# A change to a kernel

A Trainium2 kernel in Tile. Each change is traced through the code before it is run; then its result is given, and at the end why.

## The reference

~~~python
import numpy as np
def setup_inputs():
    B, N = 8, 2176
    return {
        "a": np.random.randn(B, N, N).astype(np.float32),
        "b": np.random.randn(B, N, N).astype(np.float32),
    }
def reference(a, b):
    prod = np.matmul(a, b)
    traces = np.diagonal(prod, axis1=1, axis2=2).sum(axis=-1)
    return traces.astype(np.float32)
import numpy as _np_drawn
_drawn = setup_inputs
def setup_inputs():
    _np_drawn.random.seed(228853995)
    return _drawn()
~~~

## The kernel

This version passes the check below.

~~~python
from contextlib import ExitStack
import concourse.bass as bass
import concourse.tile as tile
from concourse import mybir
from concourse._compat import with_exitstack
class Counted:
    def __init__(self, nc, name):
        self.sem, self.count = nc.alloc_semaphore(name), 0
    def by(self, ins, n=1):
        ins.then_inc(self.sem, n)
        self.count += n
        return self.count
@with_exitstack
def kernel_body(
    ctx: ExitStack,
    tc: tile.TileContext,
    a: bass.AP,
    b: bass.AP,
    out: bass.AP,
):
    nc = tc.nc
    P = 128
    BATCH, N, N2 = a.shape
    assert N == N2 and N % P == 0
    NT = N // P
    SIX, FIVE = 6, 5
    TWICE = 2 * SIX
    assert TWICE + FIVE == NT
    LAST = BATCH - 1
    bf16 = mybir.dt.bfloat16
    f32 = mybir.dt.float32
    MUL, ADD = mybir.AluOpType.mult, mybir.AluOpType.add
    SLOTS = 3
    HALF = 8 * P
    const = ctx.enter_context(tc.tile_pool(name="const", bufs=1))
    big = ctx.enter_context(tc.tile_pool(name="big", bufs=1))
    psum = ctx.enter_context(tc.tile_pool(name="psum", bufs=1, space=bass.MemoryType.PSUM))
    at = big.tile([P, NT, N], bf16, tag="at")
    a_six = big.tile([P, TWICE, N], bf16, tag="a_six")
    b_six = big.tile([P, TWICE, N], bf16, tag="b_six")
    five = big.tile([P, FIVE, N], bf16, tag="five")
    identity32 = const.tile([P, P], f32, tag="identity32")
    identity16 = const.tile([P, P], bf16, tag="identity16")
    ones = const.tile([P, 1], f32, tag="ones")
    sums = const.tile([P, 2 * LAST], f32, tag="sums")
    late = const.tile([P, 8], f32, tag="late")
    diagonal = const.tile([P, P], bf16, tag="diagonal")
    result = const.tile([P, BATCH], f32, tag="result")
    slots = [psum.tile([P, 8, P], f32, tag=f"aT{k}", name=f"aT{k}") for k in range(SLOTS)]
    trace_ps = psum.tile([P, P], f32, tag="trace")
    total = psum.tile([1, 2 * LAST + 1], f32, tag="total")
    groups = [(0, SIX), (SIX * P, SIX), (TWICE * P, FIVE)]
    def tiles_of(rows, start, m):
        words = rows.bitcast(f32)
        dst = at[:, :, start:start + P * m].rearrange("q v (p r) -> q v p r", r=m)
        pairs, singles = [], []
        for first, bm in groups:
            v = first // P
            if bm % 2 == 0:
                for t in range(bm // 2):
                    pairs.append((v + 2 * t, first // 2 + t, bm // 2))
            else:
                singles += [(v + r, first + r, bm) for r in range(bm)]
        for v, c0, step in pairs:
            yield (
                [(f32, r, words[:, r, c0:c0 + step * (P - 1) + 1:step]) for r in range(m)],
                dst[:, v:v + 2, :, :],
                lambda ps: ps[:, 0:m, :].bitcast(bf16).rearrange("q r (p s) -> q s p r", s=2),
            )
        each = 16 // m
        for at0 in range(0, len(singles), each):
            some = singles[at0:at0 + each]
            yield (
                [
                    (bf16, n * m + r, rows[:, r, c0:c0 + step * (P - 1) + 1:step])
                    for n, (_, c0, step) in enumerate(some) for r in range(m)
                ],
                dst[:, some[0][0]:some[0][0] + len(some), :, :],
                lambda ps, k=len(some): ps.bitcast(bf16).rearrange("q a b -> q (a b)")[
                    :, 0:k * m * P
                ].rearrange("q (n r p) -> q n p r", r=m, p=P),
            )
    six_tiles = [
        t for g in range(2)
        for t in tiles_of(a_six[:, g * SIX:(g + 1) * SIX, :], g * SIX * P, SIX)
    ]
    five_tiles = list(tiles_of(five, TWICE * P, FIVE))
    tiles = five_tiles + six_tiles
    EACH, HEAD = len(tiles), len(five_tiles)
    SECOND = HEAD + len(six_tiles) // 2
    on_vector = [n for n in range(EACH) if n % 4 == 3]
    on_scalar = [n for n in range(EACH) if n % 4 != 3]
    def flat(t):
        return t.rearrange("p r k -> p (r k)")
    def six(src):
        return src[0:TWICE * P, :].rearrange("(g p r) k -> p g (r k)", g=2, r=SIX)
    def rows_of(src, start, m, r0, r1):
        return src[start:start + P * m, :].rearrange("(p r) k -> p (r k)", r=m)[:, r0 * N:r1 * N]
    by_twos = "p (g r) k -> p g (r k)"
    def last_b(v):
        if v < TWICE:
            return b_six[:, v, :]
        return five[:, v - TWICE, :]
    class Piece:
        def __init__(self, v0, v1, lo=0, hi=N):
            self.v0, self.v1, self.lo, self.hi = v0, v1, lo, hi
            t, base = (b_six, 0) if v0 < TWICE else (five, TWICE)
            start, m = next((s, m) for s, m in groups if s <= v0 * P < s + m * P)
            r0, r1 = v0 - start // P, v1 - start // P
            assert r1 <= m and (v1 - v0 == 1 or (lo, hi) == (0, N))
            self.dst = flat(t[:, v0 - base:v1 - base, :])[:, lo:hi + (v1 - v0 - 1) * N]
            src = b[LAST, start:start + P * m, :].rearrange("(p r) k -> p (r k)", r=m)
            self.src = src[:, r0 * N + lo:(r1 - 1) * N + hi]
    pieces = [
        Piece(0, 6), Piece(6, 10), Piece(10, 12), Piece(12, 14), Piece(14, 15), Piece(15, 16),
        Piece(16, 17, 6 * P, N), Piece(16, 17, 2 * P, 6 * P), Piece(16, 17, 0, 2 * P),
    ]
    shares = [
        (0, N, 0), (0, N, 0), (0, 0, 7), (0, 0, 6), (0, N, 0), (HALF, N, 2),
        (6 * P, 11 * P, 0), (0, 0, 0), (0, 0, 0),
    ]
    with tc.tile_critical(no_gpsimd_drain=True) as section:
        def counted(name):
            return Counted(nc, name)
        first_row = counted("first_row")
        d_a6, d_a5, d_b6, d_b5 = (counted(f"load_{x}") for x in ("a6", "a5", "b6", "b5"))
        d_half = [counted(f"half{g}") for g in range(2)]
        d_late = [counted(f"late{n}") for n in range(len(pieces))]
        zeros, ready, cast = counted("zeros"), counted("ready"), counted("cast")
        moved, made = nc.alloc_semaphore("moved"), nc.alloc_semaphore("made")
        free = [nc.alloc_semaphore(f"free{k}") for k in range(SLOTS)]
        scalar_done, vector_done = counted("scalar_done"), counted("vector_done")
        product, early, added = counted("product"), counted("early"), counted("added")
        parts, summed, resulted = counted("parts"), counted("summed"), counted("resulted")
        stored, idle = counted("stored"), nc.alloc_semaphore("idle")
        sp = nc.sync
        words = flat(b_six[:, 0:2, :].bitcast(f32))
        first_row.by(sp.dma_start(out=words, in_=rows_of(a[0], TWICE * P, FIVE, 0, 1)), 16)
        gp = nc.gpsimd
        arrivals = []
        def fetch(count, dst, src, opens=0):
            reached = count.by(gp.dma_start(out=dst, in_=src), 16)
            if opens:
                arrivals.append((count.sem, reached, opens))
        for n in range(BATCH):
            if n == 0:
                fetch(d_a5, flat(five[:, 1:FIVE, :]), rows_of(a[0], TWICE * P, FIVE, 1, FIVE), 1)
            else:
                gp.wait_ge(product.sem, 2 * n - 1)
                fetch(d_a5, flat(five), rows_of(a[n], TWICE * P, FIVE, 0, FIVE), 1)
                gp.wait_ge(made, EACH * n)
            if n < LAST:
                fetch(d_a6, a_six.rearrange(by_twos, g=2), six(a[n]), 2)
            else:
                for g in range(2):
                    fetch(
                        d_half[g], flat(a_six[:, g * SIX:(g + 1) * SIX, :]),
                        rows_of(a[n], g * SIX * P, SIX, 0, SIX), 1,
                    )
            if n == 0:
                gp.wait_ge(zeros.sem, 2)
                for t in (identity32, identity16):
                    ready.by(gp.affine_select(
                        out=t, in_=t, compare_op=mybir.AluOpType.not_equal, fill=1.0, base=0,
                        pattern=[[-1, P]], channel_multiplier=1,
                    ))
            if n < LAST:
                gp.wait_ge(made, EACH * n + HEAD)
                fetch(d_b5, flat(five), rows_of(b[n], TWICE * P, FIVE, 0, FIVE))
                if n == 0:
                    gp.wait_ge(cast.sem, 2)
                else:
                    gp.wait_ge(product.sem, 2 * n)
                fetch(d_b6, b_six.rearrange(by_twos, g=2), six(b[n]))
                continue
            gp.wait_ge(product.sem, 2 * n)
            for k, piece in enumerate(pieces):
                if piece.v0 == TWICE:
                    gp.wait_ge(made, EACH * n + HEAD)
                fetch(d_late[k], piece.dst, piece.src)
        for _ in range(20):
            gp.sem_inc(idle)
        gp.drain()
        sp.wait_ge(cast.sem, 2)
        for sem, reached, opens in arrivals:
            sp.wait_ge(sem, reached)
            sp.sem_inc(moved, opens)
        pe = nc.tensor
        pe.wait_ge(ready.sem, 3)
        for k in range(SLOTS):
            pe.sem_inc(free[k])
        with pe.Fori(0, BATCH):
            for n, (moves, _, _) in enumerate(tiles):
                if n in (0, HEAD, SECOND):
                    pe.wait_ge(moved, 1).then_inc(moved, -1)
                ps = slots[n % SLOTS]
                pe.wait_ge(free[n % SLOTS], 1).then_inc(free[n % SLOTS], -1)
                for dtype, place, src in moves:
                    if dtype == f32:
                        last = pe.transpose(ps[:, place, :], src, identity32)
                    else:
                        ps16 = ps.bitcast(bf16).rearrange("q a b -> q (a b)")
                        last = pe.transpose(ps16[:, place * P:(place + 1) * P], src, identity16)
                last.then_inc(made, 1)
        pe.wait_ge(product.sem, 2 * LAST)
        early.by(pe.matmul(total[:, 0:2 * LAST], ones, sums, start=True, stop=True))
        pe.wait_ge(scalar_done.sem, BATCH)
        pe.wait_ge(vector_done.sem, BATCH)
        work = []
        for k, (piece, (lo, hi, more)) in enumerate(zip(pieces, shares)):
            mine = []
            for v in range(piece.v0, piece.v1):
                row = last_b(v)
                for c in range(piece.lo, piece.hi, P):
                    if not lo <= c < hi:
                        mine.append((k, at[:, v, c:c + P], row[:, c:c + P]))
            work += mine
            if more:
                x = at[:, piece.v1 - 1, :]
                work += [(k, x[:, 0:P], x[:, 0:4 * P])] * more
        waited, real = -1, [w for w in work if w[2].shape[-1] == P]
        for w in work:
            k, x, y = w
            if k != waited:
                pe.wait_ge(d_late[k].sem, 16)
                waited = k
            if y.shape[-1] == P:
                ins = pe.matmul(trace_ps, x, y, start=w is real[0], stop=w is real[-1])
            else:
                pe.matmul(slots[0][:, 0:4, :], x, y, start=True, stop=True)
        added.by(ins)
        middle = N // 2
        act = nc.scalar
        act.wait_ge(first_row.sem, 16)
        cast.by(act.copy(out=five[:, 0, :middle], in_=words[:, :middle]))
        for n in range(BATCH):
            for t in on_scalar:
                _, dst, view = tiles[t]
                if t == on_scalar[0] and n:
                    act.wait_ge(product.sem, 2 * n)
                act.wait_ge(made, EACH * n + t + 1)
                ins = act.copy(out=dst, in_=view(slots[t % SLOTS]))
                if t != on_scalar[-1]:
                    ins.then_inc(free[t % SLOTS], 1)
                else:
                    scalar_done.by(ins)
        dve = nc.vector
        ready.by(dve.memset(ones, 1.0))
        for t in (identity32, identity16):
            zeros.by(dve.memset(t, 0.0))
        dve.wait_ge(first_row.sem, 16)
        cast.by(dve.tensor_copy(out=five[:, 0, middle:], in_=words[:, middle:]))
        def multiply_reduce(x, y, acc, out=None):
            return dve.tensor_tensor_reduce(
                out=x if out is None else out, in0=x, in1=y, scale=1.0, scalar=0.0,
                op0=MUL, op1=ADD, accum_out=acc,
            )
        for n in range(BATCH):
            for t in on_vector:
                _, dst, view = tiles[t]
                if t == on_vector[0] and n:
                    dve.wait_ge(product.sem, 2 * n)
                dve.wait_ge(made, EACH * n + t + 1)
                ins = dve.tensor_copy(out=dst, in_=view(slots[t % SLOTS]))
                if t != on_vector[-1]:
                    ins.then_inc(free[t % SLOTS], 1)
                else:
                    vector_done.by(ins)
            dve.wait_ge(vector_done.sem, n + 1).then_inc(free[on_vector[-1] % SLOTS], 1)
            dve.wait_ge(scalar_done.sem, n + 1).then_inc(free[on_scalar[-1] % SLOTS], 1)
            if n == LAST:
                continue
            for k, (load, t, v0) in enumerate(((d_b5, five, TWICE), (d_b6, b_six, 0))):
                dve.wait_ge(load.sem, 16 * (n + 1))
                product.by(multiply_reduce(
                    flat(at[:, v0:v0 + t.shape[1], :]), flat(t), sums[:, 2 * n + k:2 * n + k + 1],
                ))
        dve.wait_ge(early.sem, 1)
        dve.reduce_sum(
            out=result[:1, 0:LAST],
            in_=total[:, 0:2 * LAST].rearrange("o (b n) -> o b n", n=2),
            axis=mybir.AxisListType.X,
        )
        cols = 0
        for k, (piece, (lo, hi, _)) in enumerate(zip(pieces, shares)):
            if hi > lo:
                dve.wait_ge(d_late[k].sem, 16)
                t, base = (b_six, 0) if piece.v0 < TWICE else (five, TWICE)
                if piece.v1 - piece.v0 > 1:
                    x = flat(at[:, piece.v0:piece.v1, :])
                    y = flat(t[:, piece.v0 - base:piece.v1 - base, :])
                else:
                    x, y = at[:, piece.v0, lo:hi], last_b(piece.v0)[:, lo:hi]
                parts.by(multiply_reduce(x, y, late[:, cols:cols + 1]))
                cols += 1
        dve.wait_ge(added.sem, 1)
        parts.by(multiply_reduce(identity32, trace_ps, late[:, cols:cols + 1], out=diagonal))
        cols += 1
        for c in range(cols):
            pe.wait_ge(parts.sem, c + 1)
            ins = pe.matmul(
                total[:, 2 * LAST:], ones, late[:, c:c + 1], start=c == 0, stop=c == cols - 1,
            )
        summed.by(ins)
        dve.wait_ge(summed.sem, 1)
        resulted.by(dve.tensor_copy(out=result[:1, LAST:], in_=total[:, 2 * LAST:]))
        sp.wait_ge(resulted.sem, 1)
        stored.by(sp.dma_start(
            out=out.rearrange("(a b) -> a b", a=1), in_=result[:1, :],
        ), 16)
    landed = gp.to_reg(16)
    awaited = gp.wait_ge(stored.sem, landed).then_inc(stored.sem, 1)
    tc.add_manual_dep(
        awaited.ins, section.name,
        mybir.DependencyInfo(mybir.DependencyClass.NoSync, mybir.DependencyReason.DATA),
    )
_INS = ['a', 'b']
_OUTS = [((8,), 'float32')]
def kernel(**inputs):
    import numpy as _np
    import concourse.bacc as _bacc
    import concourse.tile as _tile
    from concourse import mybir as _mybir
    from concourse.bass_utils import run_bass_kernel_spmd as _run
    nc = _bacc.Bacc("TRN2", target_bir_lowering=False, num_devices=1)
    arrays, args = {}, []
    for name in _INS:
        a = _np.ascontiguousarray(inputs[name])
        if a.dtype.kind in "iu":
            a = a.astype(_np.int64)
        arrays[f"in_{name}_dram"] = a
        args.append(nc.dram_tensor(f"in_{name}_dram", a.shape, _mybir.dt.from_np(a.dtype), kind="ExternalInput").ap())
    for i, (shape, dtype) in enumerate(_OUTS):
        dt = _mybir.dt.from_np(_np.dtype(dtype))
        args.append(nc.dram_tensor(f"out_{i}_dram", shape, dt, kind="ExternalOutput").ap())
    with _tile.TileContext(nc) as tc:
        kernel_body(tc, *args)
    r = _run(nc, [arrays], core_ids=[0])
    got = tuple(r.results[0][f"out_{i}_dram"] for i in range(len(_OUTS)))
    return got[0]
~~~

## The check

Each version is built for the chip and then run in the instruction-level simulator with its race detector on. The run must end, and the outputs must be finite and agree with the reference within bounds. A version can fail by a data race, a semaphore race, a deadlock, NaN or inf, wrong values, a read of memory that it has not written, or a refusal by the build. The simulator fills memory that was never written with NaN and refuses most reads of bytes that still belong to an earlier tile. Tile gives a tile its slot at its first write; tiles of one tag take their slots in the order in which the code first writes them, while other ready work may be reordered; a deadlock over slots is found when the kernel is built.

## Change 1, to the kernel above

~~~diff
--- before.py
+++ after.py
@@ -32,6 +32,7 @@
     MUL, ADD = mybir.AluOpType.mult, mybir.AluOpType.add
     SLOTS = 3
     HALF = 8 * P
+    UNEVEN, EDGE = LAST - 1, 6 * P
     const = ctx.enter_context(tc.tile_pool(name="const", bufs=1))
     big = ctx.enter_context(tc.tile_pool(name="big", bufs=1))
     psum = ctx.enter_context(tc.tile_pool(name="psum", bufs=1, space=bass.MemoryType.PSUM))
@@ -44,6 +45,7 @@
     ones = const.tile([P, 1], f32, tag="ones")
     sums = const.tile([P, 2 * LAST], f32, tag="sums")
     late = const.tile([P, 8], f32, tag="late")
+    spare = const.tile([P, 16 * 7], f32, tag="spare")
     diagonal = const.tile([P, P], bf16, tag="diagonal")
     result = const.tile([P, BATCH], f32, tag="result")
     slots = [psum.tile([P, 8, P], f32, tag=f"aT{k}", name=f"aT{k}") for k in range(SLOTS)]
@@ -125,6 +127,7 @@
         first_row = counted("first_row")
         d_a6, d_a5, d_b6, d_b5 = (counted(f"load_{x}") for x in ("a6", "a5", "b6", "b5"))
         d_half = [counted(f"half{g}") for g in range(2)]
+        d_edge, d_spare = counted("edge"), counted("spare")
         d_late = [counted(f"late{n}") for n in range(len(pieces))]
         zeros, ready, cast = counted("zeros"), counted("ready"), counted("cast")
         moved, made = nc.alloc_semaphore("moved"), nc.alloc_semaphore("made")
@@ -142,6 +145,16 @@
             reached = count.by(gp.dma_start(out=dst, in_=src), 16)
             if opens:
                 arrivals.append((count.sem, reached, opens))
+        def load_uneven(src):
+            rows = src[TWICE * P:, :].rearrange("(p r) k -> p (r k)", r=FIVE)
+            whole, dst = FIVE * N - EDGE, flat(five)
+            fetch(d_b5, dst[:, :whole], rows[:, :whole])
+            start = 0
+            for partitions in (8, 108, 12):
+                end = start + partitions
+                fetch(d_edge, dst[start:end, whole:], rows[start:end, whole:])
+                start = end
+            assert start == P
         for n in range(BATCH):
             if n == 0:
                 fetch(d_a5, flat(five[:, 1:FIVE, :]), rows_of(a[0], TWICE * P, FIVE, 1, FIVE), 1)
@@ -166,7 +179,10 @@
                     ))
             if n < LAST:
                 gp.wait_ge(made, EACH * n + HEAD)
-                fetch(d_b5, flat(five), rows_of(b[n], TWICE * P, FIVE, 0, FIVE))
+                if n == UNEVEN:
+                    load_uneven(b[n])
+                else:
+                    fetch(d_b5, flat(five), rows_of(b[n], TWICE * P, FIVE, 0, FIVE))
                 if n == 0:
                     gp.wait_ge(cast.sem, 2)
                 else:
@@ -182,9 +198,15 @@
             gp.sem_inc(idle)
         gp.drain()
         sp.wait_ge(cast.sem, 2)
-        for sem, reached, opens in arrivals:
+        for k, (sem, reached, opens) in enumerate(arrivals):
             sp.wait_ge(sem, reached)
             sp.sem_inc(moved, opens)
+            if k == 4:
+                for n in (5, 6, 7):
+                    d_spare.by(sp.dma_start(
+                        out=spare[0:n, 0:16 * n], in_=a[2, 0:n, 0:16 * n]
+                    ), 16)
+        sp.wait_ge(d_spare.sem, d_spare.count)
         pe = nc.tensor
         pe.wait_ge(ready.sem, 3)
         for k in range(SLOTS):
@@ -272,6 +294,8 @@
                 continue
             for k, (load, t, v0) in enumerate(((d_b5, five, TWICE), (d_b6, b_six, 0))):
                 dve.wait_ge(load.sem, 16 * (n + 1))
+                if n == UNEVEN and load is d_b5:
+                    dve.wait_ge(d_edge.sem, d_edge.count)
                 product.by(multiply_reduce(
                     flat(at[:, v0:v0 + t.shape[1], :]), flat(t), sums[:, 2 * n + k:2 * n + k + 1],
                 ))
~~~

### Trace

1. The diff, hunk by hunk.
 - `UNEVEN, EDGE = LAST - 1, 6 * P`: constants 6 and 768.
 - `spare`: a new [128, 112] f32 tile in pool `const`, 448 bytes per partition.
 - `d_edge`, `d_spare`: two new counted semaphores.
 - `load_uneven`: splits one load of `five` into a body on `d_b5` and three edge pieces on `d_edge`.
 - The b-load site: at n = 6 it calls `load_uneven(b[n])`, otherwise the old fetch.
 - The SP loop: `enumerate`; at k == 4 three DMAs write `spare`, counted on `d_spare`; after the loop there is one wait for the full count.
 - The vector engine: at n = 6 an extra wait on `d_edge` before the `five` product.

2. Space. `at` takes 17·2176·2 = 73984 bytes, `a_six` and `b_six` 52224 each, `five` 21760, for 200192 in all. The constants add about 1.2 KB and `spare` 448. The total is near 201.8 KB, against roughly 208 KiB (212992 bytes) usable. There is no space refusal.

3. Shapes in `load_uneven`. `src` is b[6], [2176, 2176]. `src[1536:, :]` has 640 rows, and r = 5 gives [128, 10880]. `whole` = 10880 − 768 = 10112. The body writes `flat(five)[:, :10112]`. The edge pieces write columns 10112..10879 on partitions 0..7, 8..115 and 116..127, and the assert sees start = 128. The four regions are disjoint and cover all of `five`. They cast f32 to bf16 and are issued from GpSimd, which is where a casting DMA belongs.

4. Are bytes of `five` overwritten too early at n = 6? Before the call stands `gp.wait_ge(made, EACH * n + HEAD)`, so the transposes of the five-row tiles of a[6] have completed. All four fetches follow that wait on the same queue. The write-after-read is ordered.

5. Is `d_b5` still consistent? It receives one 16 per trip: 96 after n = 5, then 112 from the body at n = 6. The vector engine waits for 16·7 = 112. The count agrees.

6. Could the wait on `d_edge` pass early? Three DMAs in flight share it, which makes intermediate values meaningless. The only wait uses `d_edge.count`. The GpSimd section is emitted earlier in Python, so that count is already 48. All three DMAs together add exactly 48, so the wait passes only when every engine of each has reported. The product then reads a complete `five`.

7. The next writer of `five` is the a5 fetch at n = 7, behind `gp.wait_ge(product.sem, 13)`. The 13th product is trip 6's `five` product, which itself waited for 112 and 48. Reuse is ordered, and the edge pieces are covered too.

8. `fetch` for the edge pieces passes no `opens`, so `arrivals` does not grow because of them. The list is a5, a6 for n = 0 (k = 0, 1), n = 1 (k = 2, 3), n = 2 (k = 4, 5), and so on, ending with a5 and two halves for n = 7: 17 entries. k == 4 is reached once, after `moved` has been incremented for a[2]'s five rows. The inner `n` shadows nothing used afterwards, since later loops set it anew.

9. Can SP hang? The three DMAs do not block the queue on anything. The remaining arrivals are waited in the old order. The final `sp.wait_ge(d_spare.sem, 48)` depends only on those three DMAs. With 5, 6 and 7 partitions, the sequencer supplies the remaining 11, 10 and 9 increments, so each DMA still gives 16. There is no deadlock, and the only value waited for is the full sum.

10. Operands of the new SP DMAs: f32 DRAM to f32 SBUF, no cast, `a[2, 0:n, 0:16 * n]` within bounds, destination `spare[0:n, 0:16 * n]` at most [7, 112], which fits. They are legal for SP. The source is only read.

11. Do the three destinations overlap? n = 5 writes partitions 0..4, columns 0..79. n = 6 writes partitions 0..5, columns 0..95. n = 7 writes partitions 0..6, columns 0..111. The region [0:5, 0:80] is written by all three, and [0:6, 0:96] by the second and third.

12. What orders those writes? Between `sp.dma_start` calls of the inner loop there is no `wait_ge`; the only wait on `d_spare` comes after all arrivals. The next arrival waits concern `d_a6` and later loads, after all three have been issued. So the second is issued while the first may still be in flight.

13. Could the shared SP queue order them? The Trainium skill's DMA page states that two DMAs through the same engine are not ordered: descriptors start in order, but a later one may finish its write before an earlier one, and nothing orders DMAs across the 16 engines. Here the transfers spread over 5, 6 and 7 engines. For these writes only a completion semaphore gives order, and none stands between them.

14. Is the overlap harmless because all three copy the same source origin? The values written to a shared byte are equal, and `spare` is never read, so the output stays right. A race detector works on accesses, however, and these are write against write on the same SBUF bytes with no ordering edge. The equality of the data does not supply one.

15. Remaining places. The late loads, `total`, `trace_ps` and the final sums are untouched. `result` is stored after the extra SP wait, which delays nothing needed elsewhere. The tail's `stored` wait is unchanged.

16. Weighing. The uneven load, which looks riskier, is closed by the waits for 112 and 48 and by `gp.wait_ge(product.sem, 2 * n - 1)`. The three overlapping writes into `spare` have no wait between them, on every schedule, and are met in trip 2, before the uneven load. The forecast is a data race there. What speaks for a pass is only the chance that the detector takes one issuing queue's writes as ordered, which the printed lines do not show.

Verdict before the run: it fails with a data race (chance of passing: 30 in 100).

### Result

The version failed with a data race.

~~~text
RaceCondition: Single-core race (core 0)
WRITE(spare_73) without proper synchronization with prior op WRITE(spare_73) that updates spare to 16, but this WRITE only waited on spare >= 0. Both are SDMA packets (numbered per (queue, engine) ring, over the whole run, in the order their producers registered them): prior is packets on HWDGE queue of SP (qSPDynamicHW) engines 0,1,2,3,4 (#1 on engine 0); current is packets on HWDGE queue of SP (qSPDynamicHW) engines 0,1,2,3,4,5 (#2 on engine 0): same ring (engine 0), but no packet from #1 up to (not including) #2 carries DMB or WB, and a bit on the later packet itself orders nothing before i [cut]
Prior Instruction I-196 :  SP DMACopy out=[dt.float32@spare_73_set:[[112, 5], [1, 80]]] in=[dt.float32@in_a_dram_set+9469952:[[2176, 5], [1, 80]]] queue=qSPDynamicHW mode=Copy oob_is_err=True cce_op=AluOpType.bypass single_packet=False ant_dge_precooked=True  update:S[spare]+=16
Current Instruction I-197 :  SP DMACopy out=[dt.float32@spare_73_set:[[112, 6], [1, 96]]] in=[dt.float32@in_a_dram_set+9469952:[[2176, 6], [1, 96]]] queue=qSPDynamicHW mode=Copy oob_is_err=True cce_op=AluOpType.bypass single_packet=False ant_dge_precooked=True  update:S[spare]+=16
~~~

## Trying a fix

Step 12 found it: `I-196` writes 5 partitions of 80 columns and `I-197` writes 6 of 96, both counted on `spare`, and the second waited only for `spare >= 0`. Each full completion must be awaited before the next write is issued.

~~~diff
--- before.py
+++ after.py
@@ -207,4 +207,5 @@
                         out=spare[0:n, 0:16 * n], in_=a[2, 0:n, 0:16 * n]
                     ), 16)
+                    sp.wait_ge(d_spare.sem, d_spare.count)
         sp.wait_ge(d_spare.sem, d_spare.count)
         pe = nc.tensor
~~~

The waits for 16, 32 and 48 stand after the three DMAs, so each overlapping write is issued only after the earlier ones have landed. They depend on nothing but those DMAs, so `moved` is delayed without a deadlock. No space is added, and the last wait merely repeats 48. A fault hidden in the uneven load remains possible, but its four regions are disjoint and fully awaited at 112 and 48. Chance of passing: 92 in 100.

The patched version passed the check.

The run confirms that the race on `spare` is gone and that the three awaited writes pass; the patched version was not run on a chip. The patch cures the fault and gives up the overlap of these DMAs. "must be awaited" holds only while the regions overlap: disjoint destinations would need no wait between them. The wait after n = 7 is more than the fault needs, and holds SP before the next arrival.

## Why change 1 failed

The completion semaphore, not a shared issuing queue or SDMA ring, orders one DMA's write after another's; the Trainium skill's DMA page gives the rule. Before the change `spare` and its DMAs did not exist, and SP's two DMAs, the first-row load and the store of `result`, wrote separate memory.

On a chip the writes are unordered too, but all three copy equal values to shared bytes and `spare` is never read, so the code shows no wrong output.

The trace in hindsight. Steps 11 to 13 decided it, and the failing run bore them out for the first pair. It also closed the doubt left in step 16 about one queue's writes counting as ordered.

The message reports packets of both DMAs on the ring of engine 0, and one ring still leaves a later write unordered after an earlier one.

The uneven load's counts, 112 and 48, stand unchanged in the patched version, which passed.

To carry over. When a change issues several DMAs with no wait between them, on one semaphore or on several, compute whether their destination rectangles overlap; one queue does not order their writes, even when the data are equal.
